# A change to a kernel

A Trainium2 kernel in raw Bass. Each change is traced through the code before it is run; then its result is given, and at the end why.

## The inputs

From the reference program:

~~~python
D_MODEL = 2048
BATCH = 1
SEQ = 256
DEPTH = 1
N_HEADS = 16
QK_NOPE_DIM = 128
QK_ROPE_DIM = 64
QK_HEAD_DIM = QK_NOPE_DIM + QK_ROPE_DIM
V_HEAD_DIM = 128
Q_LORA_RANK = 512
KV_LORA_RANK = 512
ROPE_THETA = 10000.0
Q_BLOCK = 128
POOL_WINDOWS = (2, 4, 8, 16)
POOL_GROUPS = 4
POOL_GROUP_DIM = D_MODEL // 8
POOL_WIDTH = POOL_GROUPS * POOL_GROUP_DIM
N_BRANCHES = 2
D_FF = (8 * D_MODEL + 3 * 256 - 1) // (3 * 256) * 256
EPS = 1e-6
IN_SPLITS = (Q_LORA_RANK, KV_LORA_RANK, QK_ROPE_DIM, POOL_WIDTH, N_BRANCHES * D_MODEL)
D_IN = sum(IN_SPLITS)
CHUNK = 64
SB_HEADS = 8
SB_HEAD_DIM = 128
SB_WIDTH = SB_HEADS * SB_HEAD_DIM
SGU_GROUPS = 8
SGU_GROUP_DIM = 128
SGU_WIDTH = SGU_GROUPS * SGU_GROUP_DIM
SGU_LEN = 128
D_FF_2 = 4 * D_MODEL
IN_COLS = 3 * SB_WIDTH + 2 * SGU_WIDTH + 2 * D_MODEL
_drawn_inputs = setup_inputs
def setup_inputs(seed=0):
    out = dict(first_inputs(seed))
    for name, value in second_inputs(seed + 1).items():
        if name != "x":
            out[name + "_2"] = value
    return out
def setup_inputs(seed=0):
    import zlib
    import numpy as np
    out = dict(_drawn_inputs(seed))
    spreads = {}
    factors = {'attn_norm_g': 4.413,
     'b_gate': 8.0,
     'q_a_norm_g': 8.0,
     'kv_a_norm_g': 8.0,
     'q_norm_g': 8.0,
     'k_norm_g': 8.0,
     'pool_scale': 14.532,
     'ffn_norm_g': 12.816,
     'g_q_2': 200.0,
     'g_k_2': 200.0,
     'sgu_ln_g_2': 38.384,
     'sgu_ln_b_2': 200.0,
     'b_spatial_2': 31.616,
     'g_mix_2': 5.24,
     'g_ff_2': 8.0}
    for name, (base, spread) in spreads.items():
        noise = np.random.default_rng([zlib.crc32(name.encode()), seed]).standard_normal(out[name].shape)
        drawn = base * np.exp(spread * noise) if base else spread * noise
        out[name] = __import__('jax').numpy.asarray(drawn.astype(out[name].dtype))
    for name, factor in factors.items():
        out[name] = (out[name] * factor).astype(out[name].dtype)
    return out
~~~

## The kernel

This version passes the check below. Parts that the changes do not touch are left out, as marked.

~~~python
import numpy as np
import concourse.bass as bass
from concourse import mybir
F32 = mybir.dt.float32
F32R = mybir.dt.float32r
I32 = mybir.dt.int32
ALU = mybir.AluOpType
ACT = mybir.ActivationFunctionType
AX = mybir.AxisListType
P = 128
TOK = 2
S = TOK * P
D = 2048
KC = D // P
N = 512
EPS = 1e-6
Q_RANK, KV_RANK, ROPE, POOL = 512, 512, 64, 1024
NOPE, VDIM, HEADS = 128, 128, 16
QK = NOPE + ROPE
HALF = ROPE // 2
POOL_WINDOWS = (2, 4, 8, 16)
D_FF = 5632
COL_KV = Q_RANK
COL_KR = COL_KV + KV_RANK
COL_POOL = COL_KR + ROPE
COL_GATE = COL_POOL + POOL
PAIRS = HEADS // 2
SM_SCALE = QK ** -0.5
SB = 1024
SB_HEADS = 8
SGU = 1024
GROUPS = 8
CHUNK = 64
D_FF2 = 8192
COL_U = 3 * SB
COL_VS = COL_U + SGU
COL_GATE2 = COL_VS + SGU
SB_SCALE = 128 ** -0.5
RAW = 4
SPLIT = 4
LEAD = 4
LO_CREDIT = 2 * RAW
EVAC_CREDIT = 2
NB1 = D_FF // N
NB2 = D_FF2 // N
C_ID, C_CAUSAL, C_AFTER, C_ONES, C_PAST, C_FREQ = 0, 128, 512, 640, 768, 896
C_END = 928
TWO_PI = 2 * np.pi
PI_1 = 6.28125
PI_2 = float(np.float32(np.round((TWO_PI - PI_1) * 2 ** 21) / 2 ** 21))
PI_3 = float(TWO_PI - PI_1 - PI_2)
MAGIC = 1.5 * 2 ** 23
PI_MAX = 3.1415925
FULL = (KC, N)
SHORT = (4, N)
SUB = [FULL, (4, 2 * QK), SHORT]
PLAN = [
    ("in", 1, [FULL, FULL, (KC, ROPE), FULL, FULL]),
    ("pool", 2, [(8, N), (8, N)]),
    ("heads_first", 1, SUB),
    ("heads", (PAIRS - 2) // 2, SUB + SUB),
    ("heads_last", 1, SUB),
    ("attn_o", 1, [(KC - 4, N)] * 2 + [SHORT] * 2 + [FULL] * 2),
    ("out", 1, [FULL] * 4),
    ("ffn_first", 1, [FULL, FULL]),
    ("ffn", NB1 - 2, [FULL, FULL] + [SHORT] * 4),
    ("ffn_last", 1, [FULL, FULL] + [SHORT] * 8),
    ("in2", 1, [FULL] * 10),
    ("gates2", SB_HEADS // 2 - 1, [FULL] * 2),
    ("gates2_last", 1, [FULL] * 2),
    ("mix2", 4, [(8, N), (8, N)]),
    ("out2", 1, [FULL] * 4),
    ("ffn2_first", 1, [FULL]),
    ("ffn2", NB2 - 2, [FULL] + [SHORT] * 4),
    ("ffn2_last", 1, [FULL] + [SHORT] * 8),
]
class At:
    def __init__(self, name, i=0):
        gran = panel = 0
        for stage, turns, panels in PLAN:
            sizes = [k // 2 for k, _ in panels]
            if stage == name:
                break
            gran += turns * sum(sizes)
            panel += turns * len(panels)
        self.i, self.panels = i, panels
        self.gran0, self.panel0 = gran, panel
        self.starts = [sum(sizes[:p]) for p in range(len(sizes) + 1)]
        self.per = self.starts[-1]
        assert turns == 1 or self.per % (2 * RAW) == 0
    def gran(self, p, k=0):
        return self.i * self.per + (self.gran0 + self.starts[p] + k)
    def slot(self, p, k=0):
        return (self.gran0 + self.starts[p] + k) % SPLIT
    def raw_slot(self, p, k=0):
        return (self.gran0 + self.starts[p] + k) // 2 % RAW
    def loads(self, p, k=0):
        return self.i * (16 * self.per // (2 * RAW)) + 16 * ((self.gran0 + self.starts[p] + k) // (2 * RAW) + 1)
    def end(self, p):
        return self.gran(p, self.panels[p][0] // 2)
    def panel(self, p):
        return self.i * len(self.panels) + (self.panel0 + p)
    def pair(self, p):
        return (self.panel0 + p) % 2
def two_blocks(nc, x, positions, attn_norm_g, w_in, b_gate, q_a_norm_g, w_q_b, kv_a_norm_g, w_kv_b,
# ... lines 106 to 110 left out
    def place(name, shape, dtype=F32, offset=None):
        size = 4 * int(np.prod(shape[1:]))
        if offset is None:
            offset = at_byte[0]
            at_byte[0] += (size + 31) // 32 * 32
        return nc.alloc_sbuf_tensor_at(name, shape, dtype, offset=offset)
    xres = place("xres", [P, TOK, D])
    lhs_hi = place("lhs_hi", [P, KC, S], F32R)
    lhs_lo = place("lhs_lo", [P, KC, S], F32R)
    raw = place("raw", [P, RAW, 4, N])
    w_hi = place("w_hi", [P, SPLIT, 2, N], F32R)
    w_lo = place("w_lo", [P, SPLIT, 2, N], F32R)
    mix = place("mix", [P, TOK, 2 * D])
    act_t = place("act_t", [P, KC, S])
    low_at = at_byte[0]
    low_hi = place("low_hi", [P, 8, S], F32R)
    low_lo = place("low_lo", [P, 8, S], F32R)
    qk_t = place("qk_t", [P, 16, S], offset=low_at)
    con = place("con", [P, C_END])
    cols = place("cols", [P, 16])
    small = place("small", [P, 96])
    cosd = place("cosd", [P, TOK, ROPE])
    sind = place("sind", [P, TOK, ROPE])
    krr = place("krr", [P, TOK, ROPE])
    pos_i = place("pos_i", [P, TOK], I32)
    arena = place("arena", [P, 6144])
    assert at_byte[0] <= nc.sbuf_base + nc.sbuf_bytes_remaining, at_byte[0]
    def part(start, *shape):
        size = int(np.prod(shape))
        ap = arena[:, start:start + size]
        if len(shape) == 2:
            return ap.rearrange("p (a b) -> p a b", a=shape[0])
        if len(shape) == 3:
            return ap.rearrange("p (a b c) -> p a b c", a=shape[0], b=shape[1])
        return ap
    gain = part(0, D)
    pool_a = part(2048, 4, 384)
    gain_cq = part(3584, N)
    gain_ckv = part(4096, N)
    junk = part(4608, N)
    q_rows = part(0, TOK, 2, QK)
    k_rows = part(768, TOK, 2, QK)
    v_rows = part(1536, TOK, 2, VDIM)
    q_tn = part(2048, 2, S)
    k_tn = part(2560, 2, S)
    p_t = part(2048, 2, 384)
    q_tr = part(3072, 2, S)
    k_tr = part(3584, 2, S)
    gate_tmp = part(3072, TOK, N)
    probs = part(4096, 2, 384)
    squares = part(4096, TOK, 2, QK)
    rope_a = part(4096, TOK, 2, ROPE)
    rope_b = part(4352, TOK, 2, ROPE)
    gain_q = part(5120, QK)
    gain_k = part(5312, QK)
    bias = part(5504, N)
    act_f = part(2048, TOK, N)
    hid = part(3072, TOK, N)
    vs = part(0, TOK, SGU)
    us = part(2048, TOK, SGU)
    vb = part(4096, TOK, SB)
    z_neg = part(0, 384)
    z_pos = part(384, 384)
    z_abs = part(768, 384)
    att = part(1152, 384)
# ... lines 176 to 187 left out
    ident = con[:, C_ID:C_ID + P]
    causal = con[:, C_CAUSAL:C_CAUSAL + 384]
    after = con[:, C_AFTER:C_AFTER + P]
# ... lines 191 to 194 left out
    x_inv = small[:, 72:74]
    x_ss = small[:, 74:82].rearrange("p (t b) -> p t b", t=TOK)
    inv_x = small[:, 82:90]
    kr_ss, cq_ss, cq_inv = small[:, 16:18], small[:, 18:20], small[:, 20:22]
# ... lines 199 to 202 left out
    pairs = [nc.alloc_psum_tensor(f"pair{i}", [P, TOK, N], F32) for i in range(2)]
    aux = nc.alloc_psum_tensor("aux", [P, 4, N], F32)
    third = aux[:, 2:4, :]
    sem = nc.alloc_semaphore
    raw_loaded = [sem(f"raw_loaded{r}") for r in range(RAW)]
    hi_ready = sem("hi_ready")
    lo_ready = sem("lo_ready")
    gran_used = sem("gran_used")
    evac_done = sem("evac_done")
    ident_loaded = sem("ident_loaded")
    x_loaded = [sem(f"x_loaded{b}") for b in range(4)]
    x_inv_ready = sem("x_inv_ready")
    loaded = {n: sem("loaded_" + n) for n in (
        "con", "pos", "cols", "cq", "pool", "qk", "bias", "gain", "qk2", "ln")}
    side_go = sem("side_go")
    bias_used = sem("bias_used")
    sumsq = sem("sumsq")
    ms_ready = sem("ms_ready")
    rms_ready = sem("rms_ready")
    rows_ready = sem("rows_ready")
    turned = sem("turned")
    lhs_hi_ready = sem("lhs_hi_ready")
    lhs_ready = sem("lhs_ready")
    angles = sem("angles")
    sines = sem("sines")
    pool_mm = sem("pool_mm")
    pool_out = sem("pool_out")
    low_rows = sem("low_rows")
    low_turned = sem("low_turned")
    low_hi_ready = sem("low_hi_ready")
    low_ready = sem("low_ready")
    mix_ones = sem("mix_ones")
    kr_sq = sem("kr_sq")
    gate_in = sem("gate_in")
    gate_out = sem("gate_out")
    q_sq = sem("q_sq")
    kv_sq = sem("kv_sq")
    qk_done = sem("qk_done")
    qk_turned = sem("qk_turned")
    qk_copied = sem("qk_copied")
    scored = sem("scored")
    max_ready = sem("max_ready")
    exp_done = sem("exp_done")
    p_ready = sem("p_ready")
    p_turned = sem("p_turned")
    p_copied = sem("p_copied")
    av_done = sem("av_done")
    av_stored = sem("av_stored")
    act_ready = sem("act_ready")
    hid_ready = sem("hid_ready")
    hid_turned = sem("hid_turned")
    hid_hi_ready = sem("hid_hi_ready")
    hid_lo_ready = sem("hid_lo_ready")
    qk2_sq = sem("qk2_sq")
    qk2_ready = sem("qk2_ready")
    qk2_turned = sem("qk2_turned")
    qk2_copied = sem("qk2_copied")
    gelu_done = sem("gelu_done")
# ... lines 261 to 277 left out
    def token_rows(ap):
        return ap.rearrange("(t p) n -> p t n", p=P)
    block = nc.Block()
    with block:
        @block.sync
        def _(sp):
            def load(at, p, w, col, row0=0, groups=None):
                kch, n = at.panels[p]
                for g in range(kch // 4) if groups is None else groups:
                    k = 2 * g
                    sp.wait_ge(lo_ready, at.gran(p, k) + 2)
                    rows = w[bass.ds(row0 + g * 4 * P, 4 * P), bass.ds(col, n)]
                    sp.dma_start(raw[:, at.raw_slot(p, k), :, 0:n],
                                 rows.rearrange("(c p) n -> p c n", p=P)
                                 ).then_inc(raw_loaded[at.raw_slot(p, k)], 16)
            w1, w2 = w_in[0], w_in_2[0]
            at = At("in")
            sp.dma_start(ident, consts[:, C_ID:C_ID + P]).then_inc(ident_loaded, 16)
            for b in range(4):
                blk = slice(b * N, (b + 1) * N)
# ... lines 298 to 305 left out
            def sub(at, p, u):
                load(at, p, w1, u * N + COL_GATE)
                load(at, p + 1, w_q_b[0], u * (2 * QK))
                load(at, p + 2, w_kv_b[0], (u * P) * 4)
# ... lines 310 to 326 left out
            def ffn_block(at, i):
                load(at, 0, w_ffn_gate[0], i * N + N)
                load(at, 1, w_ffn_up[0], i * N + N)
                for j in range(4):
                    load(at, 2 + j, w_ffn_down[0], j * N, i * N)
# ... lines 332 to 352 left out
            def ffn2_block(at, i):
                load(at, 0, w_ff1_2[0], i * N + N)
                for j in range(4):
                    load(at, 1 + j, w_ff2_2[0], j * N, i * N)
# ... lines 357 to 368 left out
        def _(pool):
            def to_all(dst, row, what):
                pool.dma_start(dst, row.partition_broadcast(P)).then_inc(loaded[what], 16)
            pool.dma_start(con[:, P:C_END], consts[:, P:C_END]).then_inc(loaded["con"], 16)
            with nc.allow_non_contiguous_dma("a few columns"):
# ... lines 374 to 403 left out
        def _(act):
            def hi(at, p, k0, k1, after_panel=None):
                for k in range(k0, k1):
                    width = at.panels[p][1] if after_panel is None else after_panel
                    act.wait_ge(raw_loaded[at.raw_slot(p, k)], at.loads(p, k))
                    act.wait_ge(gran_used, at.gran(p, k) + 1)
                    h = (at.gran0 + at.starts[p] + k) % 2
                    nc.scalar.activation(w_hi[:, at.slot(p, k), :, 0:width],
                                         raw[:, at.raw_slot(p, k), 2 * h:2 * h + 2, 0:width],
                                         ACT.Copy).then_inc(hi_ready, 1)
            def panel_done(at, p):
                act.wait_ge(gran_used, at.end(p) + SPLIT)
            def root(n_before, dst, src):
                act.wait_ge(ms_ready, n_before + 1)
                nc.scalar.activation(dst, src, ACT.Sqrt).then_inc(rms_ready, 1)
            def squares_of(b, at=None, p=None):
                if at is not None:
                    act.wait_ge(evac_done, at.panel(p) + 1 + EVAC_CREDIT)
                for t in range(TOK):
                    nc.scalar.activation(mix[:, 1, 2 * D - N:2 * D], xres[:, t, b * N:(b + 1) * N],
                                         ACT.Square, accum_out=x_ss[:, t, b:b + 1])
                    act.drain()
                if b == 3:
                    act.sem_inc(sumsq, 1)
            def x_norm(n_roots):
                root(n_roots, x_inv, x_inv)
            def piece(r, p, free=None):
                act.wait_ge(turned, 8 * r + p + 1)
                if free is not None:
                    act.wait_ge(gran_used, free)
                kq, t = p // 2, p % 2
                nc.scalar.activation(lhs_hi[:, 4 * kq:4 * kq + 4, t * P:(t + 1) * P],
                                     aux[:, p % 4, :].rearrange("p (c t) -> p c t", c=4),
                                     ACT.Copy).then_inc(lhs_hi_ready, 1)
            def pieces(r, kq, free=None):
                piece(r, 2 * kq, free)
                piece(r, 2 * kq + 1, free)
            def refill(kq):
                nc.scalar.activation(lhs_hi[:, 4 * kq:4 * kq + 4, :], act_t[:, 4 * kq:4 * kq + 4, :],
                                     ACT.Copy).then_inc(lhs_hi_ready, 1)
            def bridge(r, at, p, nxt, between=None):
                for kq in range(3):
                    hi(at, p, 4 + 2 * kq, 6 + 2 * kq)
                    pieces(r, kq, at.gran(p, 2 * kq + 2) + SPLIT)
                hi(at, p, 10, 12)
                if between is not None:
                    between()
                hi(nxt, 0, 4, 6)
                pieces(r, 3, at.gran(p, 8) + SPLIT)
                hi(nxt, 0, 6, 8)
            act.sem_inc(gran_used, SPLIT)
            at = At("in")
            for b in range(4):
                pieces(0, b)
                hi(at, 0, 2 * b, 2 * b + 2)
                if b:
                    squares_of(b - 1)
            squares_of(3)
            hi(at, 1, 0, 2)
            x_norm(0)
            hi(at, 1, 2, 8)
            act.wait_ge(angles, 1)
            nc.scalar.activation(cosd[:, :, 0:HALF], cosd[:, :, HALF:ROPE], ACT.Sin)
            nc.scalar.activation(sind[:, :, HALF:ROPE], sind[:, :, 0:HALF], ACT.Sin)
            act.drain().then_inc(sines, 1)
            act.wait_ge(x_inv_ready, 1)
            def low_squares(p):
                panel_done(at, p)
                for t in range(TOK):
                    nc.scalar.activation(junk, pairs[at.pair(p)][:, t, :], ACT.Square,
                                         scale=x_inv[:, t:t + 1], accum_out=cq_ss[:, t:t + 1])
                    act.drain()
                act.sem_inc(sumsq, 1)
            for p in range(2, 5):
                hi(at, p, 0, 4)
                if p == 4:
                    low_squares(3)
                    root(1, cq_inv, cq_inv)
                if p == 3:
                    panel_done(at, 2)
                    for t in range(TOK):
                        nc.scalar.activation(junk[:, 0:ROPE], pairs[at.pair(2)][:, t, 0:ROPE], ACT.Square,
                                             scale=x_inv[:, t:t + 1], accum_out=kr_ss[:, t:t + 1])
                        act.drain()
                    act.sem_inc(kr_sq, 1)
                hi(at, p, 4, 8)
                if p == 4:
                    for b in range(4):
                        act.wait_ge(pool_mm, b + 1)
                        nc.scalar.activation(act_t[:, 2 * b:2 * b + 2, :],
                                             aux[:, b, :].rearrange("p (c t) -> p c t", c=2), ACT.Copy)
                    act.drain().then_inc(pool_out, 1)
            nxt = At("pool")
            hi(nxt, 0, 0, 4)
            for j in range(8):
                act.wait_ge(pool_mm, 4 + j // 2 + 1)
                act.wait_ge(loaded["cols"], 32)
                nc.scalar.activation(low_hi[:, j, :], aux[:, j // 2, (j % 2) * S:(j % 2 + 1) * S], ACT.Copy,
                                     scale=cols[:, j:j + 1]).then_inc(low_hi_ready, 1)
            low_squares(4)
            root(2, cq_inv, cq_inv)
            with act.Fori(0, 2) as i:
                at = At("pool", i)
                for p in range(2):
                    hi(at, p, 4, 8)
            def turned_low():
                for q in range(4):
                    act.wait_ge(low_turned, q + 1)
                    c0, t = 4 * (q // 2), q % 2
                    nc.scalar.activation(low_hi[:, c0:c0 + 4, t * P:(t + 1) * P],
                                         aux[:, q, :].rearrange("p (c t) -> p c t", c=4),
                                         ACT.Copy).then_inc(low_hi_ready, 1)
            def attend_a(u):
                root(u + 2, inv, inv)
            def attend_b(u):
                act.wait_ge(qk_turned, u)
                nc.scalar.activation(q_tn, aux[:, 0, :].rearrange("p (h t) -> p h t", h=2), ACT.Copy)
                nc.scalar.activation(k_tn, aux[:, 1, :].rearrange("p (h t) -> p h t", h=2), ACT.Copy)
                nc.scalar.activation(q_tr[0:ROPE], aux[0:ROPE, 2, :].rearrange("p (h t) -> p h t", h=2),
                                     ACT.Copy)
                nc.scalar.activation(k_tr[0:ROPE], aux[0:ROPE, 3, :].rearrange("p (h t) -> p h t", h=2),
                                     ACT.Copy)
                act.drain().then_inc(qk_copied, 1)
            def attend_c(u):
                act.wait_ge(max_ready, u)
                for h in range(2):
                    for t in range(TOK):
                        c = slice(0, P) if t == 0 else slice(P, 3 * P)
                        nc.scalar.activation(probs[:, h, c], probs[:, h, c], ACT.Exp,
                                             bias=row_max[:, 2 * t + h:2 * t + h + 1],
                                             accum_out=row_sum[:, 2 * t + h:2 * t + h + 1])
                act.drain().then_inc(exp_done, 1)
            def attend_d(u):
                act.wait_ge(p_turned, u)
                nc.scalar.activation(p_t, aux[:, 2:4, 0:384], ACT.Copy).then_inc(p_copied, 1)
            def attend_e(u):
                act.wait_ge(av_done, u)
                nc.scalar.activation(act_t[:, bass.ds(u * 2 - 2, 2), :],
                                     aux[:, 0, :].rearrange("p (h t) -> p h t", h=2), ACT.Copy
                                     ).then_inc(av_stored, 1)
            def rows_q(at, p, u):
                panel_done(at, p)
                nc.scalar.activation(squares, pairs[at.pair(p)][:, :, 0:2 * QK].rearrange(
                    "p t (h d) -> p t h d", h=2), ACT.Square).then_inc(q_sq, 1)
            def rows_kv(at, p, u):
                panel_done(at, p)
                kv = pairs[at.pair(p)][:].rearrange("p t (h d) -> p t h d", h=2)
                act.wait_ge(q_sq, u * 2 + 2)
                nc.scalar.activation(squares[:, :, :, 0:NOPE], kv[:, :, :, 0:NOPE], ACT.Square)
                nc.scalar.activation(v_rows, kv[:, :, :, NOPE:NOPE + VDIM], ACT.Copy)
                act.drain().then_inc(kv_sq, 1)
# ... lines 555 to 611 left out
            def hid_turn(b, c0=0):
                for t in range(TOK):
                    act.wait_ge(hid_turned, b * 2 + t + 1)
                    nc.scalar.activation(low_hi[:, c0:c0 + 4, t * P:(t + 1) * P],
                                         aux[:, t, :].rearrange("p (c t) -> p c t", c=4),
                                         ACT.Copy).then_inc(hid_hi_ready, 1)
            def gate_function(at, p, b, func, src):
                panel_done(at, p)
                act.wait_ge(hid_ready, b + 1)
                for t in range(TOK):
                    nc.scalar.activation(act_f[:, t, :], src[:, t, :], func, scale=x_inv[:, t:t + 1])
                act.drain().then_inc(act_ready, 1)
# ... lines 624 to 631 left out
            def block(at, i, last=False):
                hi(at, 0, 4, 8)
                hid_turn(i)
                hi(at, 1, 0, 4)
                gate_function(at, 0, i + 1, ACT.Sigmoid, pairs[at.pair(0)][:])
                hi(at, 1, 4, 8)
                for j in range(4):
                    hi(at, 2 + j, 0, 2)
                    if last and j == 2:
                        hid_turn(NB1 - 1, 4)
                hi(at, 5, 2, 6)
# ... lines 643 to 660 left out
            def values2(at, p):
                panel_done(at, p)
                for t in range(TOK):
                    nc.scalar.activation(vb[:, t, (p - 8) * N:(p - 7) * N], pairs[at.pair(p)][:, t, :],
                                         ACT.Copy, scale=x_inv[:, t:t + 1])
                act.drain().then_inc(gelu_done, 1)
            def next_key(head):
                nc.scalar.activation(k_head, qk_t[:, bass.ds(head + 8, 1), :].rearrange("p a t -> p (a t)"),
                                     ACT.Copy)
                act.drain().then_inc(keys_copied, 1)
# ... lines 671 to 673 left out
            for p in range(1, 10):
                panel_done(at, p - 1)
                src = pairs[at.pair(p - 1)]
                if p <= 4:
# ... lines 678 to 685 left out
                    for t in range(TOK):
                        act.wait_ge(qk2_turned, 2 * p + t - 1)
                        nc.scalar.activation(qk_t[:, 4 * p - 4:4 * p, t * P:(t + 1) * P],
                                             aux[:, t, :].rearrange("p (c t) -> p c t", c=4),
                                             ACT.Copy).then_inc(qk2_copied, 1)
                    hi(at, p, 10, 12)
                elif p <= 8:
# ... lines 693 to 715 left out
            def head2(at, p, head, last=False):
# ... lines 717 to 730 left out
                if last:
                    for kq in range(3):
                        act.wait_ge(gran_used, at.gran(p, 2 * kq + 2) + SPLIT)
                        refill(kq)
                        if kq:
# ... lines 736 to 770 left out
            def block2(at, i, last=False):
                hi(at, 0, 4, 8)
                hid_turn(i + NB1)
                hi(at, 1, 0, 4)
                gate_function(at, 0, i + (NB1 + 1), ACT.Relu, third)
                hi(at, 1, 4, 8)
                if last:
                    hid_turn(NB1 + NB2 - 1, 4)
                hi(at, 4, 2, 6)
# ... lines 780 to 785 left out
        def _(dve):
            v = nc.vector
            def lo(at, p, k0, k1, width=None):
                for k in range(k0, k1):
                    n = at.panels[p][1] if width is None else width
                    h = (at.gran0 + at.starts[p] + k) % 2
                    dve.wait_ge(hi_ready, at.gran(p, k) + 1)
                    v.tensor_tensor(w_lo[:, at.slot(p, k), :, 0:n],
                                    raw[:, at.raw_slot(p, k), 2 * h:2 * h + 2, 0:n],
                                    w_hi[:, at.slot(p, k), :, 0:n].bitcast(F32),
                                    ALU.subtract).then_inc(lo_ready, 1)
            def panel_done(at, p):
                dve.wait_ge(gran_used, at.end(p) + SPLIT)
            def inverse_root(n_roots, dst, src, count, between=None):
                v.tensor_scalar(dst, src, 1.0 / count, EPS, ALU.mult, ALU.add).then_inc(ms_ready, 1)
                if between is not None:
                    between()
                dve.wait_ge(rms_ready, n_roots + 1)
                v.reciprocal(dst, dst)
                dve.drain()
            def x_norm(n_sums, n_roots):
                dve.wait_ge(sumsq, n_sums + 1)
                v.tensor_reduce(ss[:, 0:2], x_ss, AX.X, ALU.add)
                dve.drain()
                inverse_root(n_roots, x_inv, ss[:, 0:2], D)
                dve.sem_inc(x_inv_ready, 1)
            def gained(b):
                c = slice(b * N, (b + 1) * N)
                v.tensor_tensor(mix[:, :, c], xres[:, :, c],
                                gain[:, c].unsqueeze(1).broadcast_to([P, TOK, N]), ALU.mult
                                ).then_inc(rows_ready, 2)
            def pieces(n_hi, kq):
                for p in (2 * kq, 2 * kq + 1):
                    dst = slice(p % 2 * P, (p % 2 + 1) * P)
                    dve.wait_ge(lhs_hi_ready, n_hi + p + 1)
                    v.tensor_tensor(lhs_lo[:, 4 * kq:4 * kq + 4, dst],
                                    aux[:, p % 4, :].rearrange("p (c t) -> p c t", c=4),
                                    lhs_hi[:, 4 * kq:4 * kq + 4, dst].bitcast(F32),
                                    ALU.subtract).then_inc(lhs_ready, 1)
            def refill(n_hi, kq):
                dve.wait_ge(lhs_hi_ready, n_hi + kq + 1)
                c = slice(4 * kq, 4 * kq + 4)
                v.tensor_tensor(lhs_lo[:, c, :], act_t[:, c, :], lhs_hi[:, c, :].bitcast(F32),
                                ALU.subtract).then_inc(lhs_ready, 2)
            def bridge(n_hi, at, p, nxt, last_rows, between=None):
# ... lines 831 to 842 left out
                lo(nxt, 0, 6, 8)
            def rope(dst, src, tmp_a, tmp_b, heads):
                def table(t):
                    return t if heads is None else t.unsqueeze(2).broadcast_to([P, TOK, heads, ROPE])
                def halves(ap):
                    if heads is None:
                        return ap[:, :, 0:HALF], ap[:, :, HALF:ROPE]
                    return ap[:, :, :, 0:HALF], ap[:, :, :, HALF:ROPE]
                c, s = table(cosd[:]), table(sind[:])
                v.tensor_tensor(tmp_a, src, c, ALU.mult)
                v.tensor_tensor(halves(tmp_b)[0], halves(src)[1], halves(s)[0], ALU.mult)
                v.tensor_tensor(halves(tmp_b)[1], halves(src)[0], halves(s)[1], ALU.mult)
                dve.drain()
                v.tensor_tensor(dst, tmp_a, tmp_b, ALU.add)
                dve.drain()
# ... lines 858 to 883 left out
            def rope_tables():
                dve.wait_ge(sines, 1)
                v.tensor_copy(cosd[:, :, HALF:ROPE], cosd[:, :, 0:HALF])
                v.tensor_scalar(sind[:, :, 0:HALF], sind[:, :, HALF:ROPE], -1.0, None, ALU.mult)
# ... lines 888 to 894 left out
                lo(at, 0, 2 * b, 2 * b + 2)
            lo(at, 1, 0, 2)
            x_norm(0, 0)
            lo(at, 1, 2, 4)
            def low_norm(p, n_sums, n_roots, gains, rows):
                dve.wait_ge(sumsq, n_sums + 1)
                inverse_root(n_roots, cq_inv, cq_ss, Q_RANK)
                v.tensor_tensor(cq_inv, cq_inv, x_inv, ALU.mult)
                dve.drain()
                for t in range(TOK):
                    ins = v.scalar_tensor_tensor(rows[:, t, :], pairs[at.pair(p)][:, t, :],
                                                 cq_inv[:, t:t + 1], gains, ALU.mult, ALU.mult)
                dve.drain().then_inc(evac_done, 1)
            for p in range(1, 5):
                if p > 1:
                    lo(at, p, 0, 4)
                panel_done(at, p - 1)
                if p <= 2:
                    for t in range(TOK):
                        v.tensor_scalar(u_rows[:, t, (p - 1) * N:p * N], pairs[at.pair(p - 1)][:, t, :],
                                        x_inv[:, t:t + 1], None, ALU.mult)
                    dve.drain().then_inc(evac_done, 1)
                if p == 2:
                    rope_tables()
                if p == 3:
                    dve.wait_ge(loaded["qk"], 32)
                    dve.wait_ge(kr_sq, 1)
                    for t in range(TOK):
                        v.scalar_tensor_tensor(krr[:, t, :], pairs[at.pair(2)][:, t, 0:ROPE],
                                               x_inv[:, t:t + 1], gain_k[:, NOPE:QK], ALU.mult, ALU.mult)
                    dve.drain().then_inc(evac_done, 1)
                    ta = junk[:, 128:256].rearrange("p (t f) -> p t f", t=TOK)
                    tb = junk[:, 256:384].rearrange("p (t f) -> p t f", t=TOK)
                    rope(krr[:], krr[:], ta, tb, None)
                if p == 4:
                    dve.wait_ge(loaded["cq"], 32)
                    low_norm(3, 1, 1, gain_cq, cq_rows)
                lo(at, p, 4, 8)
                if p == 1:
                    rope_angles()
            nxt = At("pool")
            lo(nxt, 0, 0, 4)
            for j in range(8):
                dve.wait_ge(low_hi_ready, j // 2 * 2 + 2)
                v.scalar_tensor_tensor(low_lo[:, j, :], aux[:, j // 2, (j % 2) * S:(j % 2 + 1) * S],
                                       cols[:, j:j + 1], low_hi[:, j, :].bitcast(F32),
                                       ALU.mult, ALU.subtract).then_inc(low_ready, 1)
            panel_done(at, 4)
            low_norm(4, 2, 2, gain_ckv, ckv_rows)
            dve.sem_inc(low_rows, 1)
            with dve.Fori(0, 2) as i:
                at = At("pool", i)
                for p in range(2):
                    lo(at, p, 4, 8)
                    panel_done(at, p)
                    v.tensor_copy(mix[:, :, bass.ds(i * (2 * N) + p * N, N)], pairs[at.pair(p)][:]
                                  ).then_inc(evac_done, 1)
            def turned_low():
                for q in range(4):
                    dve.wait_ge(low_hi_ready, 8 + q + 1)
                    c0, t = 4 * (q // 2), q % 2
                    v.tensor_tensor(low_lo[:, c0:c0 + 4, t * P:(t + 1) * P],
                                    aux[:, q, :].rearrange("p (c t) -> p c t", c=4),
                                    low_hi[:, c0:c0 + 4, t * P:(t + 1) * P].bitcast(F32),
                                    ALU.subtract).then_inc(low_ready, 1)
            def per_head(scales, first, n):
                return scales[:, first:first + 4].rearrange("p (t h) -> p t h", t=TOK).unsqueeze(3).broadcast_to(
                    [P, TOK, 2, n])
            def attend_a(u):
                v.tensor_tensor(ss[:, 4:8].rearrange("p (t h) -> p t h", t=TOK),
                                ss[:, 4:8].rearrange("p (t h) -> p t h", t=TOK),
                                kr_ss.unsqueeze(2).broadcast_to([P, TOK, 2]), ALU.add)
                dve.drain()
                inverse_root(u + 2, inv, ss, QK)
                v.tensor_tensor(q_rows, q_rows, per_head(inv, 0, QK), ALU.mult)
                v.tensor_tensor(k_rows[:, :, :, 0:NOPE], k_rows[:, :, :, 0:NOPE], per_head(inv, 4, NOPE),
                                ALU.mult)
                v.tensor_tensor(k_rows[:, :, :, NOPE:QK], krr[:].unsqueeze(2).broadcast_to([P, TOK, 2, ROPE]),
                                per_head(inv, 4, ROPE), ALU.mult)
                dve.drain()
            def attend_b(u):
                qr = q_rows[:, :, :, NOPE:QK]
                rope(qr, qr, rope_a, rope_b, 2)
                dve.sem_inc(qk_done, 1)
# ... lines 979 to 1046 left out
            def add_branch(pair, col):
                a = mix[:, :, bass.ds(col + D, N)]
                m = mix[:, :, bass.ds(col, N)]
                v.tensor_tensor(a, a, pairs[pair][:], ALU.mult)
                dve.drain().then_inc(evac_done, 1)
                v.tensor_tensor(m, m, a, ALU.add)
                dve.drain().then_inc(rows_ready, 2)
            def add_x(at, p, col, pair=None):
                panel_done(at, p)
                xs = xres[:, :, col:col + N]
                ps = pairs[at.pair(p) if pair is None else pair][:]
                v.tensor_tensor(xs, xs, ps, ALU.add)
                dve.drain().then_inc(evac_done, 1)
# ... lines 1060 to 1078 left out
            def last_branch():
                panel_done(at, 5)
                add_branch(at.pair(5), 3 * N)
# ... lines 1082 to 1091 left out
                def last_block():
                    add_x(at, 3, 3 * N)
                    gained(3)
                bridge(n_hi, at, 3, nxt, last_block)
            out_panels(At("out"), At("ffn_first"), 20, 1)
            def hid_turn(b, c0=0):
                for t in range(TOK):
                    dve.wait_ge(hid_hi_ready, b * 2 + t + 1)
                    v.tensor_tensor(low_lo[:, c0:c0 + 4, t * P:(t + 1) * P],
                                    aux[:, t, :].rearrange("p (c t) -> p c t", c=4),
                                    low_hi[:, c0:c0 + 4, t * P:(t + 1) * P].bitcast(F32),
                                    ALU.subtract).then_inc(hid_lo_ready, 1)
            def silu_gate(at, p, b):
                dve.wait_ge(act_ready, b + 1)
                for t in range(TOK):
                    v.scalar_tensor_tensor(hid[:, t, :], pairs[at.pair(p)][:, t, :], x_inv[:, t:t + 1],
                                           act_f[:, t, :], ALU.mult, ALU.mult)
                dve.drain().then_inc(evac_done, 1)
            def times_up(at, p):
                panel_done(at, p)
                for t in range(TOK):
                    v.scalar_tensor_tensor(hid[:, t, :], pairs[at.pair(p)][:, t, :], x_inv[:, t:t + 1],
                                           hid[:, t, :], ALU.mult, ALU.mult)
                dve.drain().then_inc(evac_done, 1)
                dve.sem_inc(hid_ready, 1)
# ... lines 1117 to 1178 left out
            def panel_taken(n):
                dve.wait_ge(gelu_done, n)
                dve.sem_inc(evac_done, 1)
# ... lines 1182 to 1261 left out
            def mix_turn(at, i):
                m = mix[:, :, bass.ds(i * N, N)]
                panel_done(at, 0)
                v.tensor_tensor(m, m, pairs[at.pair(0)][:], ALU.mult)
                dve.drain().then_inc(evac_done, 1)
# ... lines 1267 to 1281 left out
            def last_mix():
                panel_done(at, 1)
                add_branch(at.pair(1), 3 * N)
# ... lines 1285 to 1287 left out
            def relu_square(at, b, src):
                dve.wait_ge(act_ready, b + 1)
                for t in range(TOK):
                    v.scalar_tensor_tensor(hid[:, t, :], src[:, t, :], x_inv[:, t:t + 1], act_f[:, t, :],
                                           ALU.mult, ALU.mult)
                dve.drain().then_inc(evac_done, 1)
                dve.sem_inc(hid_ready, 1)
# ... lines 1295 to 1297 left out
            def block2(at, i, last=False):
                lo(at, 0, 4, 8)
                hid_turn(i + NB1)
                lo(at, 1, 0, 4)
                relu_square(at, i + (NB1 + 1), third)
                for j in range(4):
                    lo(at, 1 + j, 4, 6)
                    if last and j == 1:
                        hid_turn(NB1 + NB2 - 1, 4)
                    add_x(at, 1 + j, j * N, j % 2)
# ... lines 1308 to 1316 left out
        def _(pe):
            def group(at, p, g, left, c0, ps, start, stop):
                kch, n = at.panels[p]
                hi_t, lo_t = left
                for h in range(2):
                    k = 2 * g + h
                    pe.wait_ge(lo_ready, at.gran(p, k) + 1 + LO_CREDIT)
                    s = at.slot(p, k)
                    for c in range(2):
                        ch = 2 * k + c
                        for t in range(TOK):
# ... lines 1328 to 1332 left out
                            mm = nc.tensor.matmul(ps[:, t, 0:n], x_lo, w_hi[:, s, c, 0:n], start=False,
                                                  stop=stop and ch == kch - 1)
                    mm.then_inc(gran_used, 1)
            def bank_free(at, p):
                pe.wait_ge(evac_done, at.panel(p) - 1 + EVAC_CREDIT)
            def gemm(at, p, left, c0=0, groups=None, ps=None, start=True, stop=True):
                ps = pairs[at.pair(p)] if ps is None else ps
                kch = at.panels[p][0]
                groups = range(kch // 4) if groups is None else groups
                if groups[0] == 0:
                    bank_free(at, p)
                for g in groups:
                    group(at, p, g, left, c0, ps, start, stop)
            wide, low = (lhs_hi, lhs_lo), (low_hi, low_lo)
            def turn(dst, src):
                return nc.tensor.transpose(dst, src, ident[0:src.shape[0], :])
            def pieces(r, f, kq):
                pe.wait_ge(rows_ready, 8 * r + 2 * kq + 2)
                for p in (2 * kq, 2 * kq + 1):
                    if p >= 4:
                        pe.wait_ge(lhs_ready, 8 * f + p - 3)
                    for c in range(4):
                        ins = turn(aux[:, p % 4, c * P:(c + 1) * P],
                                   mix[:, p % 2, (4 * kq + c) * P:(4 * kq + c + 1) * P])
                    ins.then_inc(turned, 1)
            def gemm_after(at, f, left, c0=0, r=None, ps=None):
                for g in range(4):
                    pe.wait_ge(lhs_ready, 8 * f + 2 * g + 2)
                    gemm(at, 0, left, c0, [g], ps)
                    if g == 1:
                        pieces(r, f, 3)
            def last_panel(at, p, r, f):
                for g in range(4):
                    gemm(at, p, wide, groups=[g])
                    if g < 3:
                        pieces(r, f, g)
            pe.wait_ge(ident_loaded, 16)
            at = At("in")
            pieces(0, 0, 0)
            for g in range(4):
                if g < 3:
                    pieces(0, 0, g + 1)
                pe.wait_ge(lhs_ready, 2 * g + 2)
                gemm(at, 0, wide, groups=[g])
            for p in range(1, 4):
                gemm(at, p, wide)
            pe.wait_ge(evac_done, 2 + EVAC_CREDIT)
            pe.wait_ge(loaded["pool"], 32)
            for c in range(8):
                dst = aux[:, c // 2, (c % 2) * S:(c % 2 + 1) * S]
                ch = slice(c * P, (c + 1) * P)
                nc.tensor.matmul(dst, u_rows[:, 0, ch], pool_a[:, c // 2, 0:S], start=True, stop=False)
                mm = nc.tensor.matmul(dst[:, P:S], u_rows[:, 1, ch], pool_a[:, c // 2, S:S + P],
                                      start=False, stop=True)
                if c % 2:
                    mm.then_inc(pool_mm, 1)
            gemm(at, 4, wide)
            pe.wait_ge(pool_out, 1)
            for j in range(8):
                dst = aux[:, j // 2, (j % 2) * S:(j % 2 + 1) * S]
                g, d = j // 2, j % 2
                for c in range(2):
                    mm = nc.tensor.matmul(dst, w_grp[:, g, c, d * P:(d + 1) * P], act_t[:, 2 * g + c, :],
                                          start=c == 0, stop=c == 1)
                if j % 2:
                    mm.then_inc(pool_mm, 1)
            with pe.Fori(0, 2) as i:
                for p in range(2):
                    for g in range(2):
                        pe.wait_ge(low_ready, 4 * g + 4)
                        gemm(At("pool", i), p, low, groups=[g])
            def turn_low():
                pe.wait_ge(low_rows, 1)
                for q in range(4):
                    rows = cq_rows if q < 2 else ckv_rows
                    for c in range(4):
                        ins = turn(aux[:, q, c * P:(c + 1) * P], rows[:, q % 2, c * P:(c + 1) * P])
                    ins.then_inc(low_turned, 1)
            def turn_qk(u):
                pe.wait_ge(qk_done, u)
                for h in range(2):
                    for t in range(TOK):
                        c = slice(h * S + t * P, h * S + (t + 1) * P)
                        turn(aux[:, 0, c], q_rows[:, t, h, 0:NOPE])
                        turn(aux[:, 1, c], k_rows[:, t, h, 0:NOPE])
                        turn(aux[0:ROPE, 2, c], q_rows[:, t, h, NOPE:QK])
                        ins = turn(aux[0:ROPE, 3, c], k_rows[:, t, h, NOPE:QK])
                ins.then_inc(qk_turned, 1)
            def score(u):
                pe.wait_ge(qk_copied, u)
                for h in range(2):
                    for t in range(TOK):
                        c = slice(0, P) if t == 0 else slice(P, 3 * P)
                        keys = slice(0, (t + 1) * P)
                        tok = slice(t * P, (t + 1) * P)
                        nc.tensor.matmul(aux[:, h, c], q_tn[:, h, tok], k_tn[:, h, keys], start=True, stop=False)
                        mm = nc.tensor.matmul(aux[:, h, c], q_tr[0:ROPE, h, tok], k_tr[0:ROPE, h, keys],
                                              start=False, stop=True)
                mm.then_inc(scored, 1)
            def turn_p(u):
                pe.wait_ge(p_ready, u)
                for h in range(2):
                    for b in range(3):
                        ins = turn(aux[:, 2 + h, b * P:(b + 1) * P], probs[:, h, b * P:(b + 1) * P])
                ins.then_inc(p_turned, 1)
            def values(u):
                pe.wait_ge(p_copied, u)
                for h in range(2):
                    dst = aux[:, 0, h * S:(h + 1) * S]
                    nc.tensor.matmul(dst, v_rows[:, 0, h, :], p_t[:, h, 0:S], start=True, stop=False)
                    mm = nc.tensor.matmul(dst[:, P:S], v_rows[:, 1, h, :], p_t[:, h, S:S + P],
                                          start=False, stop=True)
                mm.then_inc(av_done, 1)
            def sub(at, p, u, has_last):
                gemm(at, p, wide, groups=[0, 1])
# ... lines 1448 to 1492 left out
            def hid_turn(b):
                pe.wait_ge(hid_ready, b + 2)
                for t in range(TOK):
                    for c in range(4):
                        ins = turn(aux[:, t, c * P:(c + 1) * P], hid[:, t, c * P:(c + 1) * P])
                    ins.then_inc(hid_turned, 1)
            at = At("ffn_first")
            gemm_after(at, 3, wide, 0, 2)
            gemm(at, 1, wide)
            def block(at, i, last=False):
                gemm(at, 0, wide, groups=[0, 1])
                hid_turn(i)
                gemm(at, 0, wide, groups=[2, 3])
                gemm(at, 1, wide)
                pe.wait_ge(hid_lo_ready, i * 2 + 2)
                for j in range(4):
                    if last and j == 1:
                        hid_turn(NB1 - 1)
                    gemm(at, 2 + j, low)
# ... lines 1512 to 1522 left out
            def turn_qk2(p):
                pe.wait_ge(qk2_ready, p + 1)
                if p:
                    pe.wait_ge(qk2_copied, 2 * p)
                for t in range(TOK):
                    for c in range(4):
                        ins = turn(aux[:, t, c * P:(c + 1) * P], qk_rows[:, t, c * P:(c + 1) * P])
                    ins.then_inc(qk2_turned, 1)
            def turn_spatial():
                pe.wait_ge(loaded["ln"], 48)
                pe.wait_ge(qk2_copied, 8)
                for g in range(GROUPS):
                    ins = turn(aux[:, g // 4, (g % 4) * P:(g % 4 + 1) * P], ws_raw[:, g, :])
                ins.then_inc(ws_turned, 1)
            def spatial():
                pe.wait_ge(ln_done, 1)
                for g in range(GROUPS):
                    mm = nc.tensor.matmul(aux[:, g // 2, (g % 2) * S:(g % 2 + 1) * S].rearrange("p (t d) -> p t d", t=TOK),
                                          ws_t[:, g, :], vs[:, :, g * P:(g + 1) * P], start=True, stop=True)
                    if g % 2:
                        mm.then_inc(sgu_mm, 1)
            def turn_gated():
                pe.wait_ge(sgu_rows, 1)
                for c in range(8):
                    for t in range(TOK):
                        ins = turn(aux[:, c // 2, (c % 2) * S + t * P:(c % 2) * S + (t + 1) * P],
                                   us[:, t, c * P:(c + 1) * P])
                    if c % 2:
                        ins.then_inc(sgu_turned, 1)
            for p in range(1, 10):
                gemm(at, p, wide, groups=[0])
# ... lines 1554 to 1608 left out
            def block2(at, i, last=False):
                gemm(at, 0, wide, groups=[0, 1], ps=third)
                hid_turn(i + NB1)
                gemm(at, 0, wide, groups=[2, 3], ps=third)
                pe.wait_ge(hid_lo_ready, i * 2 + (2 * NB1 + 2))
                for j in range(4):
                    if last and j == 1:
                        hid_turn(NB1 + NB2 - 1)
                    gemm(at, 1 + j, low, ps=pairs[j % 2])
# ... lines 1618 to 1624 left out
_INS = ["x", "positions", "attn_norm_g", "w_in", "b_gate", "q_a_norm_g", "w_q_b", "kv_a_norm_g",
# ... lines 1626 to 1642 left out
    dst = np.arange(S)[None, :]
# ... lines 1644 to 1649 left out
def kernel(**inputs):
# ... lines 1651 to 1656 left out
    for name, a in named:
        arrays[f"in_{name}"] = a
        args.append(nc.dram_tensor(f"in_{name}", a.shape, mybir.dt.from_np(a.dtype), kind="ExternalInput").ap())
    args.append(nc.dram_tensor("out_x", (1, S, D), F32, kind="ExternalOutput").ap())
# ... lines 1661 to 1664 left out
~~~

## The check

Each version is built for the chip and then run in the instruction-level simulator with its race detector on. The run must end, and the outputs must be finite and agree with the reference within bounds. A version can fail by a data race, a semaphore race, a deadlock, NaN or inf, wrong values, a read of memory that it has not written, or a refusal by the build. The simulator fills memory that was never written with NaN and refuses most reads of bytes that still belong to an earlier tile.

## Change 1, to the kernel above

~~~diff
--- before.py
+++ after.py
@@ -55,7 +55,7 @@
 SHORT = (4, N)
 SUB = [FULL, (4, 2 * QK), SHORT]
 PLAN = [
-    ("in", 1, [FULL, FULL, (KC, ROPE), FULL, FULL]),
+    ("in", 1, [FULL, FULL, (KC, P), FULL, FULL]),
     ("pool", 2, [(8, N), (8, N)]),
     ("heads_first", 1, SUB),
     ("heads", (PAIRS - 2) // 2, SUB + SUB),
@@ -148,6 +148,7 @@
     gain_cq = part(3584, N)
     gain_ckv = part(4096, N)
     junk = part(4608, N)
+    kr_t = part(0, S)
     q_rows = part(0, TOK, 2, QK)
     k_rows = part(768, TOK, 2, QK)
     v_rows = part(1536, TOK, 2, VDIM)
@@ -233,6 +234,8 @@
     low_ready = sem("low_ready")
     mix_ones = sem("mix_ones")
     kr_sq = sem("kr_sq")
+    kr_copied = sem("kr_copied")
+    kr_turned = sem("kr_turned")
     gate_in = sem("gate_in")
     gate_out = sem("gate_out")
     q_sq = sem("q_sq")
@@ -477,15 +480,18 @@
             for p in range(2, 5):
                 hi(at, p, 0, 4)
                 if p == 4:
+                    act.wait_ge(kr_turned, 1)
+                    for t in range(TOK):
+                        nc.scalar.activation(junk[:, 0:ROPE], pairs[at.pair(2)][:, 1, t * ROPE:(t + 1) * ROPE],
+                                             ACT.Square, scale=x_inv[:, t:t + 1], accum_out=kr_ss[:, t:t + 1])
+                        act.drain()
+                    act.sem_inc(kr_sq, 1)
                     low_squares(3)
                     root(1, cq_inv, cq_inv)
                 if p == 3:
                     panel_done(at, 2)
-                    for t in range(TOK):
-                        nc.scalar.activation(junk[:, 0:ROPE], pairs[at.pair(2)][:, t, 0:ROPE], ACT.Square,
-                                             scale=x_inv[:, t:t + 1], accum_out=kr_ss[:, t:t + 1])
-                        act.drain()
-                    act.sem_inc(kr_sq, 1)
+                    nc.scalar.activation(kr_t[0:ROPE], pairs[at.pair(2)][0:ROPE, 0, 0:S], ACT.Copy
+                                         ).then_inc(kr_copied, 1)
                 hi(at, p, 4, 8)
                 if p == 4:
                     for b in range(4):
@@ -916,11 +922,11 @@
                     dve.drain().then_inc(evac_done, 1)
                 if p == 2:
                     rope_tables()
-                if p == 3:
+                if p == 4:
                     dve.wait_ge(loaded["qk"], 32)
                     dve.wait_ge(kr_sq, 1)
                     for t in range(TOK):
-                        v.scalar_tensor_tensor(krr[:, t, :], pairs[at.pair(2)][:, t, 0:ROPE],
+                        v.scalar_tensor_tensor(krr[:, t, :], pairs[at.pair(2)][:, 1, t * ROPE:(t + 1) * ROPE],
                                                x_inv[:, t:t + 1], gain_k[:, NOPE:QK], ALU.mult, ALU.mult)
                     dve.drain().then_inc(evac_done, 1)
                     ta = junk[:, 128:256].rearrange("p (t f) -> p t f", t=TOK)
@@ -1374,8 +1380,26 @@
                     pieces(0, 0, g + 1)
                 pe.wait_ge(lhs_ready, 2 * g + 2)
                 gemm(at, 0, wide, groups=[g])
-            for p in range(1, 4):
-                gemm(at, p, wide)
+            gemm(at, 1, wide)
+            bank_free(at, 2)
+            dst = pairs[at.pair(2)][:, 0, 0:S]
+            for k in range(KC // 2):
+                pe.wait_ge(lo_ready, at.gran(2, k) + 1 + LO_CREDIT)
+                s = at.slot(2, k)
+                for c in range(2):
+                    ch = 2 * k + c
+                    nc.tensor.matmul(dst, w_hi[:, s, c, 0:P], lhs_hi[:, ch, :], start=ch == 0, stop=False)
+                    nc.tensor.matmul(dst, w_lo[:, s, c, 0:P], lhs_hi[:, ch, :], start=False, stop=False)
+                    mm = nc.tensor.matmul(dst, w_hi[:, s, c, 0:P], lhs_lo[:, ch, :], start=False,
+                                          stop=ch == KC - 1)
+                mm.then_inc(gran_used, 1)
+            gemm(at, 3, wide, groups=[0, 1])
+            pe.wait_ge(kr_copied, 1)
+            for t in range(TOK):
+                ins = nc.tensor.transpose(pairs[at.pair(2)][:, 1, t * ROPE:(t + 1) * ROPE],
+                                          kr_t[0:ROPE, t * P:(t + 1) * P], ident[0:ROPE, 0:ROPE])
+            ins.then_inc(kr_turned, 1)
+            gemm(at, 3, wide, groups=[2, 3])
             pe.wait_ge(evac_done, 2 + EVAC_CREDIT)
             pe.wait_ge(loaded["pool"], 32)
             for c in range(8):
~~~

### Trace

1. Hunks, in order.
 - PLAN: panel 2 of "in" widens from 64 to 128 columns.
 - `kr_t = part(0, S)`: a new arena view, floats 0..255.
 - Semaphores `kr_copied` and `kr_turned` are added.
 - ScalarE: at p == 3 a copy of PSUM to `kr_t`; the rope-key squares move to p == 4, just before `low_squares(3)`.
 - VectorE: the `krr` block, with its `rope` temporaries `ta`, `tb` in `junk`, moves from p == 3 to p == 4, and reads pair bank 1.
 - TensorE: panel 2 is computed transposed into pair bank 0, then two transposes into bank 1 are placed inside panel 3.

2. Panel 2 geometry. `at.pair(2)` = 0 and `at.pair(3)` = 1. Each panel has 8 granules, so panel 2 is granules 16..23 and panel 3 is 24..31; the counts do not depend on width. The load takes `rows = w[..., bass.ds(col, n)]` with n = 128. With COL_KR = 1024 that would be columns 1024..1151, inside the matrix (the call itself is in lines left out). `hi` and `lo` use `at.panels[p][1]`, so they write 128 columns, and the new matmul reads `w_hi[:, s, c, 0:P]`. All 128 columns are written first. Product partitions 64..127 belong to pool columns and nothing reads them.

3. Are the new matmuls legal and complete? The stationary operand is [128,128] F32R and the moving one [128,256] F32R; the output is 256 fp32, half a 2 KiB bank. The start flag is at ch 0 only, and the stop at ch 15. The three products are hi·hi, lo·hi, hi·lo. For k = 0 the wait is `lo_ready >= 16 + 1 + 8`, for k = 4 it is 29, for k = 7 it is 32, the same formula as in `group`. Each k increments `gran_used` once, so eight in all. `bank_free(at, 2)` waits for evac_done 3, which is panel 0 evacuated from both banks of pair 0. This closes.

4. Is `kr_t` written over live bytes? It overlaps `gain`, which `gained` reads on VectorE. Those reads increment `rows_ready`; TensorE turns the pieces only after that, and panel 2 comes after them. ScalarE copies after `panel_done(at, 2)`, `gran_used >= 24 + 4 = 28`. The gain reads are therefore ordered before the copy. Lines 176 to 187, with other views, are left out.

5. The transposes. `kr_t[0:64, 128 tokens]` with a 64×64 identity gives [128,64], F32 throughout. TensorE waits for `kr_copied`, which is on the copy itself. Outputs are bank 1 columns 0..63 and 64..127. Bank 1 of pair 0 was released in step 3, and the ScalarE copy reads bank 0. ScalarE then waits `kr_turned >= 1` before reading bank 1, and VectorE reads it after `kr_sq`. Each pair of engines on that bank has a semaphore between them.

6. Can the new waits form a cycle? TensorE's panel 3 groups 0 and 1 need granules 24..27. ScalarE supplies `hi(at, 3, 0, 4)` before the `kr_t` copy and VectorE supplies `lo(at, 3, 0, 4)` before its `panel_done(at, 2)`. The `kr_t` copy needs only panel 2. TensorE then transposes and runs granules 28..31; VectorE's `lo(at, 3, 4, 8)` needs no `krr` work now. ScalarE's `hi(at, 4, 0, 4)` needs granules through 31, then `kr_turned`, already past. `kr_sq` follows. VectorE waits `panel_done(at, 3)` and `kr_sq`, both met. Panel 4 needs evac_done 4 - 1 + 2 = 5, which the moved `krr` block brings. No cycle appears.

7. What did the old position of the `krr` block order? `ta = junk[:, 128:256]` and `tb = junk[:, 256:384]` are written and read by VectorE in `rope`. `low_squares(3)` on ScalarE writes `junk` whole, floats 0..511, twice. Formerly `rope` stood at p == 3, before `lo(at, p, 4, 8)` of panel 3. `hi(at, 4, 0, ..)` is granule 32 and waits `gran_used >= 33`; with the credit of 4, granule 28 must be used, which needs the `lo` of granule 28, issued after `rope` and its `dve.drain()`. So `low_squares(3)`, later on ScalarE, was ordered after `rope`.

8. Does that chain survive? `rope` now runs at p == 4, after `lo(at, 4, 0, 4)`, `panel_done(at, 3)` and `dve.wait_ge(kr_sq, 1)`. ScalarE at p == 4 does `act.sem_inc(kr_sq, 1)` and then goes directly into `low_squares(3)`. That function's only wait is `panel_done(at, p)`: `gran_used >= 32 + 4 = 36`, the end of panel 3. Panel 3's granules need `lo` for 24..31, all issued by VectorE at p == 3, before `rope`. So this wait says nothing of `rope`.

9. Is there an order the other way? VectorE's first wait on the result of `low_squares(3)` is `dve.wait_ge(sumsq, n_sums + 1)` in `low_norm`, which is called after `rope` in the same turn. Before `rope` it has in this turn only the `hi_ready` waits of `lo(at, 4, 0, 4)` and `kr_sq`, all raised before `low_squares(3)` starts, the `qk` load and the panel count. The `evac_done` increment between the `krr` products and `rope` is not waited on by ScalarE there. Neither engine waits for the other.

10. Do the bytes meet? `junk` is arena floats 4608..5119; the temporaries are 4736..4991, all inside `nc.scalar.activation(junk, ...)`'s 512-float output. After `kr_sq`, VectorE runs two small `scalar_tensor_tensor` operations, a drain and then `rope`, while ScalarE runs two 512-wide squares. The engines run in parallel and the Trainium skill's overview says only semaphores synchronise them. A square landing between the write of `ta` or `tb` and the final add would also corrupt `krr`.

11. Remaining places. The new squares use only `junk[:, 0:ROPE]`, and `kr_sq` follows them, so they do not conflict with `rope`. `kr_ss` is read much later. VectorE's `krr` reads of pair 0 do not share a bank with `low_squares(3)` on pair 1. Panel 4's overwrite of pair 0 waits for the `krr` evacuation.

12. Weighing. Transposition, banks and progress all close. The unordered write of `junk` by ScalarE against VectorE's `ta` and `tb` holds on every schedule as a missing order. Wrong rope keys are only a possible consequence and come later. The forecast is a data race in SBUF.

Verdict before the run: it fails with a data race (chance of passing: 4 in 100).

### Result

The version failed with a data race.

~~~text
RaceCondition: Single-core race (core 0)
WRITE(arena_67) without proper synchronization with prior op WRITE(arena_67) which is Activation instruction #60, but this WRITE is only synchronized with Activation instructions through #58.
Prior Instruction I-1077 : ACT Activation out=[dt.float32@arena_67_set+4608:[[6144, 128], [1, 512]], dt.float32@small_62_set+19:[[96, 128], [1, 1]]] in=[dt.float32@pair1_set+512:[[1024, 128], [1, 512]], 0, dt.float32@small_62_set+73:[[96, 128], [1, 1]], 0] func=ActivationFunctionType.Square 
Current Instruction I-3456 : DVE TensorTensor out=[dt.float32@arena_67_set+4736:[[6144, 128], [1, 128]]] in=[dt.float32@krr_65_set:[[128, 128], [1, 128]], dt.float32@cosd_63_set:[[128, 128], [1, 128]]] op=AluOpType.mult 
~~~

## Trying a fix

Steps 7 to 10 found it: ACT #60 is the t = 1 square of `low_squares(3)`, writing arena 4608..5119; the DVE write at 4736 is `ta` in `rope`, synchronised through #58 only. The repair tried here supplies an increment after `rope` that ScalarE awaits.

~~~diff
--- before.py
+++ after.py
@@ -237,4 +237,5 @@
     kr_copied = sem("kr_copied")
     kr_turned = sem("kr_turned")
+    kr_roped = sem("kr_roped")
     gate_in = sem("gate_in")
     gate_out = sem("gate_out")
@@ -487,4 +488,5 @@
                         act.drain()
                     act.sem_inc(kr_sq, 1)
+                    act.wait_ge(kr_roped, 1)
                     low_squares(3)
                     root(1, cq_inv, cq_inv)
@@ -933,4 +935,5 @@
                     tb = junk[:, 256:384].rearrange("p (t f) -> p t f", t=TOK)
                     rope(krr[:], krr[:], ta, tb, None)
+                    dve.sem_inc(kr_roped, 1)
                 if p == 4:
                     dve.wait_ge(loaded["cq"], 32)
~~~

`rope` ends with `dve.drain()`, so `kr_roped` rises after the last read of `ta` and `tb`, and both squares follow it. No cycle: before `rope` VectorE needs only `hi(at, 4, 0, 4)`, panel 3, the `qk` load and `kr_sq`, all supplied before the new wait. One semaphore is added, raised once. The remaining risk is a second fault hidden by the first, such as `kr_t` against a view in the lines left out; it seems small. Chance of passing: 88 in 100.

The patched version passed the check.

The run confirms that `kr_roped` orders both squares of `low_squares(3)` after `rope`, with no new deadlock; it was not run on a chip. The patch cures the fault and keeps the whole change. It gives up the overlap of `rope` with those squares. Temporaries outside `junk` would be another place to mend. That the `qk` load comes before the new wait rests on left-out lines; the pass bears out that it arrives.

## Why change 1 failed

The rule is that scratch shared by two engines needs a semaphore path from one use to the next wherever either use writes it. The Trainium skill's overview says engines run in parallel, ordered only by semaphores, and calls unsynced access a real hazard. Before the change the credit of `gran_used` gave that path, because `rope` stood ahead of the `lo` of granule 28. On a chip a square landing between the write of `ta` or `tb` and the final add could corrupt `krr` (not run).

The trace in hindsight. Steps 7 to 10 decided it, and they hold. Recounted: granule 32 waits for `gran_used` 33, hence granule 28 used; `low_squares(3)` waits for 36. Step 2's load columns and step 4's other views rested on left-out lines; step 4's doubt over hidden arena views is eased by the simulator pass of the patched version, which still uses `kr_t`. That pass also supports the closings of steps 3, 5 and 6 in the simulator, and settles nothing about the chip.

To carry over. When a block moves to a later turn on its engine, list the scratch bytes it uses and find which waits ordered them against other engines' uses of the same scratch at the old place, then check each at the new one.
